# A change to a kernel

A Trainium2 kernel in raw Bass. Each change is traced through the code before it is run; then its result is given, and at the end why.

## The inputs

From the reference program:

~~~python
D_MODEL = 1024
BATCH = 1
SEQ = 512
DEPTH = 4
DEC_BATCH = 8
DEC_SEQ = 4
PAST_LEN = 256
PAGE_SIZE = 128
N_MIXERS = 3
N_HG_LAYERS = (DEPTH + 2) // 3
N_AT_LAYERS = (DEPTH + 1) // 3
N_RW_LAYERS = DEPTH // 3
HG_HEADS = 8
HG_DK = 128
HG_DV = D_MODEL // HG_HEADS
HG_FDIM = HG_HEADS * HG_DK
HG_CHUNK = 64
HG_F_MIN = 1e-30
AT_HEADS = 8
AT_HD = D_MODEL // AT_HEADS // 2
AT_QBLK = 128
SUBLN_EPS = 1e-5
RW_HEAD = 64
RW_HEADS = D_MODEL // RW_HEAD
RW_DECAY_LORA = 64
RW_AAA_LORA = 64
RW_GATE_LORA = 128
RW_GN_EPS = 64e-5
D_FF = 256 * ((8 * D_MODEL + 3 * 256 - 1) // (3 * 256))
RMS_EPS = 1e-6
kernel_name = 'hybrid_hgrn2_diffattn_rwkv7_decode_step'
~~~

The reference program's inputs, by name, type and shape:

~~~text
x_prompt: float32 [1, 512, 1024]
x_sample: float32 [8, 4, 1024]
cache_k: float32 [1, 20, 128, 8, 128]
cache_v: float32 [1, 20, 128, 8, 128]
page_table: int32 [8, 2]
state_hgrn: float32 [2, 8, 8, 128, 128]
state_rwkv: float32 [1, 8, 16, 64, 64]
state_shift: float32 [1, 8, 1024]
norm_mix: float32 [4, 1024]
norm_ffn: float32 [4, 1024]
final_norm: float32 [1024]
ffn_w_in: float32 [4, 1024, 5632]
ffn_w_out: float32 [4, 2816, 1024]
hg_w_in: float32 [2, 1024, 4096]
hg_lb_raw: float32 [4, 1024]
hg_norm: float32 [2, 1024]
hg_w_out: float32 [2, 1024, 1024]
at_w_in: float32 [1, 1024, 3072]
at_lam: float32 [1, 4, 64]
at_subln: float32 [1, 128]
at_w_out: float32 [1, 1024, 1024]
rw_mix: float32 [1, 6, 1024]
rw_w_rkv: float32 [1, 3, 1024, 1024]
rw_w0: float32 [1, 1024]
rw_w1: float32 [1, 1024, 64]
rw_w2: float32 [1, 64, 1024]
rw_a0: float32 [1, 1024]
rw_a1: float32 [1, 1024, 64]
rw_a2: float32 [1, 64, 1024]
rw_g1: float32 [1, 1024, 128]
rw_g2: float32 [1, 128, 1024]
rw_k_k: float32 [1, 1024]
rw_k_a: float32 [1, 1024]
rw_r_k: float32 [1, 16, 64]
rw_ln_w: float32 [1, 1024]
rw_ln_b: float32 [1, 1024]
rw_w_o: float32 [1, 1024, 1024]
~~~

## The kernel

This version passes the check below. Parts that the changes do not touch are left out, as marked.

~~~python
import math
from contextlib import ExitStack
import numpy as np
import concourse.bass as bass
from concourse import mybir
F32 = mybir.dt.float32
I32 = mybir.dt.int32
F32R = mybir.dt.float32r
ALU = mybir.AluOpType
ACT = mybir.ActivationFunctionType
AX = mybir.AxisListType
D = 1024
P = 128
KC = D // P
NP_TOK = 512
NB, TB = 8, 4
NS_TOK = NB * TB
NT = NP_TOK + NS_TOK
HALF = NT // 2
# ... lines 20 to 28 left out
NCH = NP_TOK // CH
LEVELS = 8
# ... lines 31 to 34 left out
HD = 64
# ... lines 36 to 38 left out
PAGES = 2
# ... lines 40 to 44 left out
V_W0, V_A0, V_KK, V_KA, V_RK, V_LNW, V_LNB, V_LB, V_SHIFT = 17, 18, 19, 20, 21, 22, 23, 24, 28
NV = 36
CONSTS = [("ident", P), ("ones", P), ("blocks", P), ("slopes", HEADS), ("bmask", NB),
# ... lines 48 to 60 left out
def constants():
    c = np.zeros((P, NCONST + NAT_CONST), np.float32)
    def put(name, a):
        o, w = CO[name]
        a = np.asarray(a, np.float32).reshape(-1, w)
        c[:a.shape[0], o:o + w] = a
    i = np.arange(P)
    put("ident", np.eye(P))
    put("ones", np.ones((P, P)))
    put("blocks", (i[:, None] // HD == i[None] // HD))
    put("slopes", np.tile(np.exp2(-8.0 * np.arange(1, HEADS + 1) / HEADS), (P, 1)))
    t = np.arange(NS_TOK)
# ... lines 73 to 78 stand in the diff
    r[NP_TOK::TB] = 0
    put("reset", np.tile(r, (P, 1)))
    s, u = np.arange(P)[:, None] % C2, np.arange(C2)[None]
    put("strict", s < u)
    put("incl", s <= u)
    row, key = np.arange(P)[:, None], np.arange(KEYS)[None]
    g, part, tt, new = row // NS_TOK, row % NS_TOK // TB, row % TB, key - PAST
    past = -(PAST + tt - key).astype(np.float64)
    bs = []
    for half in range(2):
        own = (new // TB == 4 * half + g) & (new % TB <= tt)
        both = np.where(key < PAST, past, np.where(own, -(tt - new % TB).astype(np.float64), NEG))
        bs.append(np.where(part < 2, both, 0.0))
    put("bs", np.concatenate(bs, 1))
    col = np.arange(P)[None]
    put("sel", (part < 2) & (col // NS_TOK == g) & (col % NS_TOK == tt))
    put("signs", np.concatenate([part == 0, part == 1], 1))
    j = np.arange(NP_TOK)[None] - (NP_TOK - P)
    q = np.arange(P)[:, None]
    put("dist", np.where(j <= q, -(q - j).astype(np.float64), NEG))
    lv = np.zeros((P, 6, 2, C2))
# ... lines 100 to 107 left out
    same = sb_ // TB == sa // TB
    up, low, inc = same & (sb_ < sa), same & (sb_ > sa), same & (sb_ <= sa)
    masks32 = np.zeros((P, 5 * NS_TOK))
# ... lines 111 to 133 left out
    def take(self, n):
        a = self.tensor[:, self.at:self.at + n]
        self.at += n
        assert self.at <= self.size, (self.at, self.size)
        return a
# ... lines 139 to 148 left out
def build(nc, T, depth=DEPTH):
    UB = unit_bases(depth)
    with ExitStack() as ctx:
        def sb(name, shape, dt=F32):
            return ctx.enter_context(nc.sbuf_tensor(name, shape, dt))
        S = Semaphores(nc, ctx)
# ... lines 155 to 160 left out
        rstd = sb("rstd", [P, NT])
# ... lines 162 to 166 left out
        scratch = sb("scratch", [P, 4])
# ... lines 168 to 174 left out
        PS = ctx.enter_context(nc.psum_tensor("ps", [P, 8, 512], F32))
# ... lines 176 to 179 left out
        def const(name, rows=P):
            o, w = CO[name]
            return consts[0:rows, o:o + w]
        def slot(k, c):
            return ring[:, k * SLOT + c * P:k * SLOT + (c + 1) * P]
        def acc(k):
            return PS[:, 2 * k:2 * k + 2, 0:HALF]
        def halves(ap):
            return ap.rearrange("p (a t) -> p a t", a=2)
        NCONST_LOADS = 5
        lamv = sb("lamv", [P, 4 * HD])
        pages = sb("pages", [1, NB * PAGES], I32)
        cell = sb("cell", [P, 64])
        ar = Arena(arena_r, SPLIT)
        hh, hl = (ar.take(KC * NT) for _ in range(2))
        wh = [ar.take(SLOT) for _ in range(2)]
        wl = [ar.take(SLOT) for _ in range(2)]
# ... lines 197 to 199 left out
        ar.at = shared
        ff_ah, ff_al = (ar.take(FU * NT) for _ in range(2))
# ... lines 202 to 205 left out
        ar = Arena(arena_t, ARENA)
        ar.take(ff_end)
        nm_acc = ar.take(NT)
# ... lines 209 to 221 stand in the diff
        ar.take(at_shared)
        at_q, at_k, at_v = (ar.take(NT) for _ in range(3))
        at_vt, at_vts = ar.take(NP_TOK), ar.take(P)
        at_rows = (NP_TOK, NP_TOK - P)
        at_sb = [H[:, 0:2 * NP_TOK], H[:, 2 * NP_TOK:2 * NP_TOK + 2 * at_rows[1]]]
        at_p = [[ar.take(w) for _ in range(2)] for w in at_rows]
# ... lines 228 to 233 left out
        at_kc, at_vc = ar.take(NB * PAGES * P), ar.take(NB * PAGES * P)
# ... lines 235 to 244 left out
        ar = Arena(arena_t, ARENA)
        ar.take(shared)
        rw_R, rw_K, rw_V = (ar.take(KC * NT) for _ in range(3))
        rw_hwa, rw_hg = ar.take(NT), ar.take(NT)
        rw_sh = ar.take(KC * 9)
        rw_ls, rw_lg = ([ar.take(P) for _ in range(2)] for _ in range(2))
        rw_lw = rw_R[:, 4 * NT:4 * NT + KC * 256]
        MW = N2 * C2
        rw_p, rw_bc, rw_kn, rw_pp, rw_rn, rw_k2, rw_be, rw_pi = (
            [b[:, n * NT:(n + 1) * NT] for b in (O, H)] for n in range(8))
        rw_y, rw_ml, rw_hv, rw_vx, rw_nx = ([b[:, 0:MW] for b in two] for two in (rw_k2, rw_be, rw_pi, rw_pp, rw_rn))
        rw_w = rw_ml
        ar = Arena(arena_t, ARENA)
# ... lines 258 to 265 left out
        rw_ms, rw_xs, rw_xts, rw_mls, rw_ys, rw_tms, rw_hvs, rw_wts, rw_ufm, rw_nutm = zip(*rw_small)
        out2 = (UB[LAYER_RW, "out"] + 2) % 4
        assert out2 < 3
        ar = Arena(ring, (out2 + 2) * SLOT)
        ar.take(out2 * SLOT)
        rw_st0, rw_st = ([ar.take(N2 * HD) for _ in range(2)] for _ in range(2))
        rw_sq = ar.take(NT)
# ... lines 273 to 286 left out
        def of_pair(area, h, t0=0, t1=NT):
            return area[:, h * NT + t0:h * NT + t1]
# ... lines 289 to 313 left out
        def _(sp):
# ... lines 315 to 420 left out
        def _(pe):
# ... lines 422 to 483 left out
            def hgrn(layer):
                L = "hg_"
                j = layer // 3
                before = ("dr_v", "dr_g", "dr_f", "dr_q")
                def project(h, first, last, head0=False):
                    for n in range(first, last):
# ... lines 490 to 492 left out
                            pe.wait_ge(S(L + "wl"), h * 4 + (KC * j + k + 1))
                        if head0 and k == 0:
                            pe.wait_ge(S(L + "hl"), 2 * KC * j + c + 1)
# ... lines 496 to 501 stand in the diff
                        if more:
                            project(h + 1, done[0], done[0] + n)
                            done[0] += n
                    ahead(3)
                    pe.wait_ge(S(L + "dr_v"), h + 1 + 1)
# ... lines 507 to 513 stand in the diff
                        if n:
                            ahead(2)
# ... lines 516 to 523 stand in the diff
                        mm.then_inc(S(L + "lvl_mm"), 1)
                        if not more and n:
                            out_block(0, n - 1)
                            if n > 1:
                                out_block(1, n - 2)
                    ahead(2)
                    if not more:
                        out_block(1, KC - 2)
# ... lines 532 to 538 stand in the diff
                    for c in range(NCH):
                        mm = pe.matmul(PS[:, 5, c * P:(c + 1) * P], hg_kt[:, c * P:(c + 1) * P],
                                       hg_vt[:, c * P:(c + 1) * P], start=True, stop=True)
# ... lines 542 to 549 stand in the diff
                    for c in range(NCH):
                        cs = slice(c * P, (c + 1) * P)
                        pe.matmul(PS[:, 4, cs], hg_vt[:, cs], hg_at[:, cs], start=True, stop=c == 0)
                        if c:
                            pe.matmul(PS[:, 4, cs], hg_s[:, (c - 1) * P:c * P], hg_qp[:, cs], start=False, stop=True)
                    pe.wait_ge(S(L + "s0_in"), h * 16 + 16)
                    pe.matmul(PS[:, 5, 0:NS_TOK], hg_vts[0:NS_TOK, :], hg_ats[0:NS_TOK, :], start=True, stop=False,
                              skip_group_check=True)
                    for b in range(NB):
                        bs = slice(b * TB, (b + 1) * TB)
                        mm = pe.matmul(PS[:, 5, bs], hg_s0[:, b * P:(b + 1) * P], hg_qp[:, NP_TOK + b * TB:NP_TOK + (b + 1) * TB],
                                       start=False, stop=b == NB - 1, skip_group_check=True)
# ... lines 562 to 600 left out
            def attention(layer):
                ident = const("ident")
                def keys(h, first, last, x_in=False):
# ... lines 604 to 613 left out
                def queries(h, first, last, head0=False):
# ... lines 615 to 643 left out
                def mix(h, more):
# ... lines 645 to 698 left out
                    pe.transpose(PS[0:NS_TOK, 1, 0:P], at_v[:, NP_TOK:NT], ident).then_inc(S("at_vt_mm"), 1)
# ... lines 700 to 702 left out
                    pe.wait_ge(S("at_kc_in"), (h + 1) * (16 * NB * PAGES))
# ... lines 704 to 735 left out
                    pe.wait_ge(S("at_vc_in"), (h + 1) * (16 * NB * PAGES))
                    for half in range(2):
# ... lines 738 to 740 left out
                        for pg in range(PAGES):
                            for g in range(4):
                                o, k0 = (half * PAGES + pg) * 16 + g * TB, ((4 * half + g) * PAGES + pg) * P
# ... lines 744 to 765 left out
            def rwkv(layer):
                base = UB[layer, "mix"]
                ident, blocks = const("ident"), const("blocks")
# ... lines 769 to 821 left out
                def key_norm(n, a):
                    pe.wait_ge(S("rw_prep_ev"), upto(PREP_EV, "kn_sq", n))
                    if n:
                        pe.wait_ge(S("rw_masked"), upto(MASKED, "smp", n - 1))
                    over_tokens(a, blocks, rw_rn[n % 2]).then_inc(S("rw_prep_mm"), 1)
# ... lines 827 to 836 left out
                def bonus(n, a):
# ... lines 838 to 840 left out
                    over_tokens(a, blocks, of_pair(rw_K, n)).then_inc(S("rw_prep_mm"), 1)
# ... lines 842 to 941 left out
                def sample_state(h):
                    s = h % 2
                    pe.wait_ge(S("rw_vx"), h + 1)
# ... lines 945 to 949 left out
                def mean(g):
# ... lines 951 to 953 left out
                    over_tokens(1, blocks, of_pair(rw_R, g)).then_inc(S("rw_gn_mm"), 1)
                def variance(g):
                    pe.wait_ge(S("rw_gn_ev"), upto(GN_EV, "sq", g))
                    over_tokens(1, blocks, rw_sq).then_inc(S("rw_gn_mm"), 1)
# ... lines 958 to 962 left out
                def pair(h):
                    s, n, g = h % 2, h + 1, h - 1
                    more, former = n < HEADS, g >= 0
# ... lines 966 to 1107 left out
        def _(act):
# ... lines 1109 to 1121 left out
            def hg_split(layer, h, n):
# ... lines 1123 to 1125 left out
                act.activation(wh[n % 2][:, 0:D], ring[:, k * SLOT:k * SLOT + D], ACT.Copy).then_inc(S("hg_wh"), 1)
            def at_split(layer, h, n):
                u = UB[layer, "mix"] + n
                act.wait_ge(S(f"slot_in{u % 4}"), h * 16 + 16 * (u // 4 + 1))
                act.activation(wh3[n][:, 0:D], ring[:, u % 4 * SLOT:u % 4 * SLOT + D], ACT.Copy).then_inc(S("at_wh"), 1)
            def rw_split(layer, n):
                u = UB[layer, "mix"] + n
                act.wait_ge(S(f"slot_in{u % 4}"), 16 * (u // 4 + 1))
                act.activation(wh[n % 2][:, 0:D], ring[:, u % 4 * SLOT:u % 4 * SLOT + D], ACT.Copy).then_inc(S("rw_wh"), 1)
# ... lines 1135 to 1158 left out
            def feed_forward(layer):
                base = UB[layer, "ff"]
                for s in range(2):
                    block0 = FC * layer + FU * s
                    def up(i, par, width, begin=False):
# ... lines 1164 to 1177 left out
                        act.activation(ff_ah[:, bass.ds((i * 2 + par) * NT, NT)], ff_gate[par], ACT.Copy).then_inc(S("ff_ah"), 1)
# ... lines 1179 to 1191 left out
            def hgrn(layer):
# ... lines 1193 to 1196 left out
                def raw(h, k, first=False):
# ... lines 1198 to 1201 left out
                    if k == 0:
                        act.wait_ge(S(L + "dr_f"), h + 1)
                        act.activation(hg_sgn, hg_sgp, ACT.Sigmoid, scale=-1.0)
                        act.activation(hg_sgp, hg_sgp, ACT.Sigmoid).then_inc(S(L + "ev_f"), 1)
                    if k == 1:
                        act.wait_ge(S(L + "dr_q"), h + 1)
                        act.activation(hg_qs, hg_qr, ACT.Sigmoid).then_inc(S(L + "ev_q"), 1)
                    if k == 3:
                        act.wait_ge(S(L + "dr_g"), h + 1 + 1)
                        act.activation(hg_gs, hg_gs, ACT.Sigmoid).then_inc(S(L + "ev_g"), 1)
# ... lines 1212 to 1218 stand in the diff
                    else:
                        for c in range(KC - 1):
# ... lines 1221 to 1227 stand in the diff
                    if not more:
                        high(L, V_HG + j, o3, hh, KC - 1)
                    act.wait_ge(S("norm_acc"), h + (sums(name_o) - j * HEADS))
# ... lines 1231 to 1248 left out
            def attention(layer):
# ... lines 1250 to 1254 left out
                def out_split(m):
# ... lines 1256 to 1258 left out
                    act.activation(wh[m % 2][:, 0:D], ring[:, u % 4 * SLOT:u % 4 * SLOT + D], ACT.Copy).then_inc(S("at_wh"), 1)
                def out_high(c):
                    act.activation(hh[:, c * NT:(c + 1) * NT], o3[:, c, :], ACT.Copy).then_inc(S("at_hh"), 1)
                def mix(h, more):
                    def probs(n):
                        keys = (NCH - n) * P
# ... lines 1265 to 1269 left out
                    def turned(n):
                        keys = (NCH - n) * P
# ... lines 1272 to 1274 left out
                        act.activation(at_at[n % 2][:, 0:keys], PS[:, 6, 0:keys], ACT.Copy).then_inc(S("at_pt_ev"), 1)
# ... lines 1276 to 1293 left out
                    act.activation(at_vts[0:NS_TOK, :], PS[0:NS_TOK, 1, 0:P], ACT.Copy).then_inc(S("at_vt_ev"), 1)
# ... lines 1295 to 1316 left out
                    act.activation(at_atn[0:NS_TOK, :], PS[0:NS_TOK, 6, 64:64 + 2 * P], ACT.Copy).then_inc(S("at_sat_ev"), 1)
# ... lines 1318 to 1340 left out
            def rwkv(layer):
                base = UB[layer, "mix"]
                root(norm_name(layer, "m"), 0)
                def high_part(src, c):
                    act.activation(hh[:, c * NT:(c + 1) * NT], of_pair(src, c), ACT.Copy).then_inc(S("rw_hh"), 1)
# ... lines 1346 to 1358 left out
                def key_root(n, a):
                    act.wait_ge(S("rw_prep_mm"), upto(PREP_MM, "kn", n))
                    act.activation(halves(rw_rn[n % 2]), acc(a), ACT.Sqrt).then_inc(S("rw_prep_ev"), 1)
                def decay(n, a):
# ... lines 1363 to 1365 left out
                    act.activation(halves(rw_p[n % 2]), acc(a), ACT.Sigmoid, bias=vec3[:, V_W0, n:n + 1]).then_inc(S("rw_prep_ev"), 1)
                def rate(n, a):
                    act.wait_ge(S("rw_prep_mm"), upto(PREP_MM, "a", n))
                    act.activation(halves(rw_be[n % 2]), acc(a), ACT.Sigmoid, bias=vec3[:, V_A0, n:n + 1]).then_inc(S("rw_prep_ev"), 1)
# ... lines 1370 to 1375 left out
                def matrix(n):
                    act.wait_ge(S("rw_mat_mm"), upto(MAT, "mt", n))
                    act.activation(rw_mt[n % 2], PS[:, 0, :], ACT.Copy).then_inc(S("rw_mt_ev"), 1)
# ... lines 1379 to 1388 left out
                def level(h, lv):
                    act.wait_ge(S("rw_y_mm"), 5 * h + lv)
                    act.activation(rw_y[h % 2], PS[:, 4, :], ACT.Copy).then_inc(S("rw_y_ev"), 1)
# ... lines 1392 to 1396 left out
                def sample_hw(h):
# ... lines 1398 to 1400 left out
                    act.activation(rw_wts[h % 2], PS[:, 5, 192:192 + NS_TOK], ACT.Copy).then_inc(S("rw_smp_ev"), 1)
                def sample_u(h):
                    act.wait_ge(S("rw_smp_mm"), upto(SMP_MM, "u", h))
                    act.activation(rw_ufm[h % 2], PS[:, 7, 0:NS_TOK], ACT.Copy).then_inc(S("rw_smp_ev"), 1)
# ... lines 1405 to 1409 left out
                def centre_square(g):
                    act.wait_ge(S("rw_oc"), g + 1)
                    act.wait_ge(S("rw_yb"), g)
                    act.activation(rw_sq, of_pair(rw_R, g), ACT.Square).then_inc(S("rw_gn_ev"), 1)
                def variance_root(g):
                    act.wait_ge(S("rw_gn_mm"), upto(GN_MM, "var", g))
                    act.activation(halves(rw_sq), acc(1), ACT.Sqrt, scale=1.0 / HD, bias=c_gn).then_inc(S("rw_gn_ev"), 1)
                def gates(g):
                    act.wait_ge(S("rw_gn_mm"), upto(GN_MM, "g", g))
                    act.activation(halves(of_pair(rw_V, g)), acc(0), ACT.Copy).then_inc(S("rw_gn_ev"), 1)
                def pair(h):
                    s, n, g = h % 2, h + 1, h - 1
                    more, former = n < HEADS, g >= 0
                    def state(c):
# ... lines 1424 to 1426 left out
                        act.activation(rw_st[s][:, c * HD:(c + 1) * HD], PS[:, 5, c * C2:c * C2 + HD], ACT.Copy).then_inc(S("rw_st"), 1)
# ... lines 1428 to 1449 left out
                    act.activation(rw_hv[s], PS[:, 6, :], ACT.Copy).then_inc(S("rw_hv_ev"), 1)
# ... lines 1451 to 1453 left out
                    act.activation(rw_nu[s], PS[:, 4, :], ACT.Copy, scale=-1.0).then_inc(S("rw_u0_ev"), 1)
                    act.wait_ge(S("rw_post_mm"), 2 * h + 2)
                    act.activation(rw_w[s], PS[:, 7, :], ACT.Copy).then_inc(S("rw_w_ev"), 1)
# ... lines 1457 to 1471 left out
                    act.activation(of_pair(rw_R, h, NP_TOK, NT), PS[:, 7, 128:128 + NS_TOK], ACT.Copy).then_inc(S("rw_o_ev"), 1)
                def out_split(m):
# ... lines 1474 to 1476 left out
                    act.activation(wh[m % 2][:, 0:D], ring[:, u % 4 * SLOT:u % 4 * SLOT + D], ACT.Copy).then_inc(S("rw_wh"), 1)
# ... lines 1478 to 1485 left out
                act.activation(halves(rw_hwa[0:HD, :]), PS[0:HD, 4:6, 0:HALF], ACT.Tanh).then_inc(S("rw_hidden"), 1)
                act.activation(halves(rw_hwa[HD:P, :]), PS[HD:P, 4:6, 0:HALF], ACT.Copy).then_inc(S("rw_hidden"), 1)
                unit(4)
                act.activation(halves(rw_hg), acc(3), ACT.Sigmoid).then_inc(S("rw_hidden"), 1)
# ... lines 1490 to 1549 left out
        def _(dve):
# ... lines 1551 to 1554 left out
            def add_squares(name, c):
                if c:
                    dve.wait_ge(S("norm_sq"), KC * nth(name) + c + 1)
                    dve.drain()
                    dve.tensor_tensor(nm_acc, nm_acc, nm_sq[c % 2], ALU.add).then_inc(S("norm_acc"), 1)
# ... lines 1560 to 1606 left out
            def feed_forward(layer):
                base = UB[layer, "ff"]
                for s in range(2):
                    block0 = FC * layer + FU * s
                    def up(i, par, width, begin=False):
# ... lines 1612 to 1623 left out
                        dve.tensor_tensor(halves(ff_lin[par]), acc(2 * par + 1), halves(rstd[:, :]), ALU.mult)
# ... lines 1625 to 1640 left out
                    for m in range(KC):
                        dve.wait_ge(S("unit_done"), base + n0 + m + 1)
                        xm = halves(X[:, m * NT:(m + 1) * NT])
                        dve.tensor_tensor(xm, xm, acc(2 + m % 2), ALU.add).then_inc(S("ff_x"), 1)
# ... lines 1645 to 1648 left out
            def hgrn(layer):
                L = "hg_"
                j = layer // 3
# ... lines 1652 to 1661 stand in the diff
                oml = lbt[:, 0:KC]
                dve.tensor_scalar(oml, lb, -1.0, 1.0, ALU.mult, ALU.add)
                hg_rest(layer, j * HEADS, 2)
# ... lines 1665 to 1670 left out
                def mix(h, more):
                    dve.tensor_copy(scratch[:, 1:2], lbt[:, bass.ds(h - j * HEADS, 1)])
                    dve.tensor_copy(scratch[:, 3:4], lbs[:, bass.ds(h + (layer - j) * KC, 1)])
                    dve.drain()
# ... lines 1675 to 1689 stand in the diff
                        dve.drain()
                        dve.wait_ge(S(L + "lvl_mm"), h * LEVELS + n + 1)
                        if n == 0:
                            dve.tensor_tensor(hg_qp, hg_q, hg_f, ALU.mult).then_inc(S(L + "lvl"), 1)
                        else:
# ... lines 1695 to 1697 left out
                            qv = hg_qp[:, 0:size].rearrange("p (m a b) -> p m a b", a=2, b=blk)
                            kv = hg_ks[:, 0:size].rearrange("p (m a b) -> p m a b", a=2, b=blk)
# ... lines 1700 to 1703 left out
                            dve.tensor_tensor(qv[:, :, 1, :], qv[:, :, 1, :],
                                              dv[:, :, 0:1].to_broadcast([P, m, blk]), ALU.mult)
                            dve.tensor_tensor(kv[:, :, 0, :], kv[:, :, 0, :],
# ... lines 1707 to 1712 stand in the diff
                                                PS[0:NS_TOK, 7 - n % 2, 0:NS_TOK])
                        cp = dve.copy_predicated(
                            hg_at.rearrange("p (c t) -> p c t", c=NCH),
                            hg_mask[:, n * P:(n + 1) * P].unsqueeze(1).to_broadcast([P, NCH, P]),
                            PS[:, 4 + n % 2, :].rearrange("p (c t) -> p c t", c=NCH))
                        if n == LEVELS - 1:
# ... lines 1719 to 1728 left out
                    for c in range(1, NCH):
                        dve.drain()
                        st = dve.scalar_tensor_tensor(hg_s[:, c * P:(c + 1) * P], hg_s[:, (c - 1) * P:c * P],
                                                      dprev[:, c:c + 1], PS[:, 5, c * P:(c + 1) * P], ALU.mult, ALU.add)
# ... lines 1733 to 1737 left out
                    dve.tensor_tensor(O[:, bass.ds((h - j * HEADS) * NT, NP_TOK)], PS[:, 4, :], hg_gs[:, 0:NP_TOK], ALU.mult)
                    dve.tensor_tensor(O[:, bass.ds((h - j * HEADS) * NT + NP_TOK, NS_TOK)], PS[:, 5, 0:NS_TOK],
                                      hg_gs[:, NP_TOK:NT], ALU.mult).then_inc(S(L + "out"), 1)
                    for b in range(NB):
                        bs = slice(b * P, (b + 1) * P)
# ... lines 1743 to 1751 left out
                    dve.tensor_tensor(nm_acc, nm_acc, nm_sq[0], ALU.add).then_inc(S("norm_acc"), 1)
# ... lines 1753 to 1756 left out
                for m in range(KC):
# ... lines 1758 to 1767 left out
                    dve.tensor_tensor(xm, xm, hg_f, ALU.add).then_inc(S(L + "x"), 1)
                    after_mixer(layer, m)
            def add_rows(L, h, base, d, accs, layer=None):
                if layer is not None:
                    ff_rest(layer, 0, 0, D)
                for m in range(KC):
# ... lines 1774 to 1778 left out
                    dve.tensor_tensor(xm, xm, acc(accs[m % len(accs)]), ALU.add).then_inc(S(L + "x"), 1)
# ... lines 1780 to 1786 left out
            def attention(layer):
# ... lines 1788 to 1808 left out
                def key_evict(h, first=False):
# ... lines 1810 to 1812 left out
                    dve.tensor_tensor(halves(at_k), acc(1), halves(rstd[:, :]), ALU.mult).then_inc(S("at_ev_k"), 1)
# ... lines 1814 to 1822 left out
                def mix(h, more):
                    def biased(n):
                        keys, par = (NCH - n) * P, n % 2
                        dve.wait_ge(S("at_score_mm"), h * NCH + n + 1)
                        sb_ = at_sb[par].rearrange("p (c k) -> p c k", c=2)[:, :, 0:keys]
                        dve.scalar_tensor_tensor(sb_, dist[:, NP_TOK - keys:].unsqueeze(1).to_broadcast([P, 2, keys]), c_slope,
                                                 PS[:, 4:6, 0:keys], ALU.mult, ALU.add).then_inc(S("at_scored"), 1)
# ... lines 1830 to 1833 left out
                    def mixed(n):
                        keys, par = (NCH - n) * P, n % 2
# ... lines 1836 to 1842 left out
                        dve.scalar_tensor_tensor(p0, p1, c_rl[par][:, 1:2], p0, ALU.mult, ALU.add).then_inc(S("at_mixed"), 1)
# ... lines 1844 to 1864 left out
                    dve.tensor_tensor(halves(at_v), acc(0), halves(rstd[:, :]), ALU.mult).then_inc(S("at_ev_v"), 1)
# ... lines 1866 to 1876 left out
                    dve.scalar_tensor_tensor(ss, at_const("bs").rearrange("p (c k) -> p c k", c=2), c_slope, PS[:, 4:6, 0:KEYS],
                                             ALU.mult, ALU.add).then_inc(S("at_scored"), 1)
# ... lines 1879 to 1901 left out
                    for n0, n1, bank in ((0, NCH, 7), (NCH, NCH + 2, 6)):
                        last = dve.tensor_tensor(at_os[:, n0 * P:n1 * P].rearrange("p (n v) -> p n v", v=P),
# ... lines 1904 to 1908 left out
                    else:
                        out_low(KC - 1)
                        for m in range(KC):
# ... lines 1912 to 1917 left out
                            dve.tensor_tensor(xm, xm, acc(m % 4), ALU.add).then_inc(S("at_x"), 1)
# ... lines 1919 to 1925 left out
            def rwkv(layer):
# ... lines 1927 to 1936 left out
                def gain(v, h):
                    return vec3[:, v, h:h + 1]
# ... lines 1939 to 1941 left out
                def low_part(src, k, c):
                    cs = slice(c * NT, (c + 1) * NT)
                    dve.wait_ge(S("rw_hh"), KC * k + c + 1)
                    dve.tensor_tensor(hl[:, cs], of_pair(src, c), hh[:, cs].bitcast(F32), ALU.subtract).then_inc(S("rw_hl"), 1)
                def keys(n):
                    dve.tensor_scalar(rw_kn[n % 2], of_pair(rw_K, n), gain(V_KK, n), None, ALU.mult).then_inc(S("rw_prep"), 1)
                def key_norm(n):
                    rn = rw_rn[n % 2]
                    dve.wait_ge(S("rw_prep_ev"), upto(PREP_EV, "kn_rt", n))
                    dve.tensor_scalar(rn, rn, 1e-12, None, ALU.max)
                    dve.drain()
                    dve.reciprocal(rn, rn)
# ... lines 1954 to 1980 left out
                def bonus(n, a):
                    dve.wait_ge(S("rw_prep_mm"), upto(PREP_MM, "bonus", n))
                    dve.tensor_tensor(halves(of_pair(rw_K, n)), acc(a), halves(of_pair(rw_V, n)), ALU.mult).then_inc(S("rw_prep"), 1)
# ... lines 1984 to 1986 left out
                def ends(n):
# ... lines 1988 to 1990 left out
                    for dst, src in ((rw_bc[s], rw_k2[s]), (rw_kn[s], rw_be[s])):
                        dve.tensor_tensor(chunks(dst[:, 0:NP_TOK], N2, C2), chunks(src[:, 0:NP_TOK], N2, C2),
                                          pc.to_broadcast([P, N2, C2]), ALU.mult)
                        last = dve.tensor_tensor(chunks(dst[:, NP_TOK:NT], NB, TB), chunks(src[:, NP_TOK:NT], NB, TB),
# ... lines 1995 to 2008 left out
                def masked(n, step, dst, bank, mask):
                    dve.wait_ge(S("rw_mat_mm"), upto(MAT, step, n))
                    dve.tensor_tensor(mat(dst), mat(PS[:, bank, :]), every(const(mask)), ALU.mult).then_inc(S("rw_masked"), 1)
                def sample_masked(n):
                    o = CO["masks32"][0]
                    dve.wait_ge(S("rw_mat_mm"), upto(MAT, "smp", n))
                    for rows in rw_rows:
                        last = dve.tensor_tensor(rw_ms[n % 2][rows, :], PS[rows, 1, 0:5 * NS_TOK], consts[rows, o:o + 5 * NS_TOK], ALU.mult)
# ... lines 2017 to 2029 left out
                def sample_second_level(h):
                    s = h % 2
                    dve.wait_ge(S("rw_smp_mm"), upto(SMP_MM, "xy", h))
                    for rows in rw_rows:
                        last = dve.tensor_tensor(rw_xts[s][rows, :], rw_xts[s][rows, :], PS[rows, 5, NS_TOK:2 * NS_TOK], ALU.subtract)
                    last.then_inc(S("rw_s_inv"), 1)
                def spread(dst, src):
                    rows = slice(0, HD + NS_TOK)
                    return dve.tensor_tensor(dst[rows, :].rearrange("p (b v) -> p b v", b=NB),
                                             src[rows, :].unsqueeze(1).to_broadcast([HD + NS_TOK, NB, HD]),
                                             const("bmask")[rows, :].unsqueeze(2).to_broadcast([HD + NS_TOK, NB, HD]), ALU.mult)
                def sample_state(h):
                    s = h % 2
                    st3 = rw_st0[s].rearrange("p (b v) -> p b v", b=NB)
                    dve.wait_ge(S("rw_dss_mm"), h + 1)
                    dve.tensor_tensor(st3, st3, chunk_ends(h)[1].to_broadcast([P, NB, HD]), ALU.mult)
                    dve.drain()
                    dve.tensor_tensor(rw_st0[s], rw_st0[s], PS[:, 5, :], ALU.add).then_inc(S("rw_state"), 1)
                def centred(g):
                    o = halves(of_pair(rw_R, g))
                    dve.wait_ge(S("rw_gn_mm"), upto(GN_MM, "mu", g))
                    dve.scalar_tensor_tensor(o, acc(1), -1.0 / HD, o, ALU.mult, ALU.add).then_inc(S("rw_oc"), 1)
                def normed(g):
                    o = of_pair(rw_R, g)
# ... lines 2054 to 2064 stand in the diff
                def pair(h):
                    s, n, g = h % 2, h + 1, h - 1
                    more, former = n < HEADS, g >= 0
# ... lines 2068 to 2075 left out
                    if more:
                        keys(n)
# ... lines 2078 to 2081 left out
                    update(1)
                    if former:
                        sample_state(g)
# ... lines 2085 to 2094 stand in the diff
                        decays(n)
                    update(4)
                    if former:
# ... lines 2098 to 2100 left out
                    eye, pc = every(const("eye64")), chunk_ends(h)[0]
                    dve.drain()
                    dve.tensor_tensor(mat(rw_at[s]), eye, pc.to_broadcast([P, N2, C2]), ALU.mult)
                    update(5)
                    if more:
                        operands(n)
                    dve.wait_ge(S("rw_gt_mm"), 2 * h + 1)
                    dve.tensor_tensor(rw_at[s], rw_at[s], PS[:, 7, :], ALU.subtract).then_inc(S("rw_at"), 1)
# ... lines 2109 to 2114 stand in the diff
                        normed(g)
                    if more:
# ... lines 2117 to 2123 stand in the diff
                        level_mask(n, 1).then_inc(S("rw_inv"), 1)
                    dve.wait_ge(S("rw_smp_ev"), upto(SMP_EV, "ut", h))
                    spread(rw_nx[s], rw_nutm[s]).then_inc(S("rw_vx"), 1)
# ... lines 2127 to 2133 left out
                def normed_input(c):
                    dve.scalar_tensor_tensor(h3[:, c, :], x3[:, c, :], vec3[:, V_MIX + layer, c:c + 1], rstd[:, :],
                                             ALU.mult, ALU.mult).then_inc(S("norm_h"), 1)
                normed_input(0)
                for c in range(KC):
# ... lines 2139 to 2143 left out
                    hs = h3[:, c, NP_TOK:NT].rearrange("p (b t) -> p b t", t=TB)
                    os_ = o3[:, c, NP_TOK:NT].rearrange("p (b t) -> p b t", t=TB)
                    dve.tensor_tensor(os_[:, :, 1:TB], hs[:, :, 0:TB - 1], hs[:, :, 1:TB], ALU.subtract)
                    dve.tensor_tensor(os_[:, :, 0], vec3[:, V_SHIFT:V_SHIFT + NB, c], hs[:, :, 0], ALU.subtract)
                    if c:
                        low_part(rw_K, 0, c - 1)
                    dve.drain()
                    mixed(0, rw_K, c).then_inc(S("rw_xm"), 1)
                low_part(rw_K, 0, KC - 1)
                sh = rw_sh.rearrange("p (c n) -> p c n", c=KC)
                dve.tensor_copy(sh[:, :, 0:1], h3[:, :, NP_TOK - 1:NP_TOK])
                dve.tensor_copy(sh[:, :, 1:9], h3[:, :, NP_TOK + TB - 1:NT:TB]).then_inc(S("rw_shift"), 1)
# ... lines 2156 to 2183 left out
                keys(0)
                rw_rest(layer, 18)
                key_norm(0)
# ... lines 2187 to 2205 left out
                sample_state(last)
                centred(last)
                out_rest(0)
# ... lines 2209 to 2214 stand in the diff
                low_part(rw_R, 3, KC - 1)
                for m in range(KC):
                    if m < KC - 2:
# ... lines 2218 to 2221 left out
                    xm = halves(X[:, m * NT:(m + 1) * NT])
                    dve.tensor_tensor(xm, xm, acc((0, 3, 1, 2)[m % 4]), ALU.add).then_inc(S("rw_x"), 1)
                    after_mixer(layer, m)
                dve.wait_ge(S("rw_sh_out"), 16)
            def lower_bounds():
# ... lines 2227 to 2233 left out
                dve.tensor_tensor(lbs[:, :].rearrange("p (l c) -> p l c", l=4), raw.rearrange("p (l c) -> p l c", l=4),
                                  mx.unsqueeze(1).to_broadcast([P, 4, KC]), ALU.subtract).then_inc(S("col_dve"), 1)
                dve.wait_ge(S("col_act"), 1)
                dve.tensor_tensor(sm, lbs[:, 0:KC], lbs[:, KC:2 * KC], ALU.add)
                for n in (2, 3):
                    dve.drain()
                    dve.tensor_tensor(sm, sm, lbs[:, n * KC:(n + 1) * KC], ALU.add)
# ... lines 2241 to 2243 left out
                dve.tensor_tensor(lbs[:, :].rearrange("p (l c) -> p l c", l=4), lbs[:, :].rearrange("p (l c) -> p l c", l=4),
                                  rs.unsqueeze(1).to_broadcast([P, 4, KC]), ALU.mult)
                dve.drain()
                dve.memset(lbs[:, 0:KC], 0.0)
                for n in (2, 3):
                    dve.drain()
                    dve.tensor_tensor(lbs[:, n * KC:(n + 1) * KC], lbs[:, n * KC:(n + 1) * KC],
                                      lbs[:, (n - 1) * KC:n * KC], ALU.add)
                dve.drain()
            dve.memset(scratch[:, 0:1], RMS_EPS)
            dve.wait_ge(S("x_in0"), 48)
            for c in range(KC):
                if c < 2:
                    hg_rest(0, 0, c)
                low("hg_", 0, V_MIX, x3, hh, hl, c)
                add_squares("n0m", c)
# ... lines 2260 to 2265 left out
            dve.reciprocal(rstd[:, 0:NT // 4], rstd[:, 0:NT // 4]).then_inc(S("fin_r"), 1)
# ... lines 2267 to 2271 left out
        def _(pool):
# ... lines 2273 to 2369 left out
    rows = [a["norm_mix"], a["norm_ffn"], a["final_norm"][None], a["hg_norm"], a["rw_mix"][0]]
# ... lines 2371 to 2437 left out
~~~

## The check

Each version is built for the chip and then run in the instruction-level simulator with its race detector on. The run must end, and the outputs must be finite and agree with the reference within bounds. A version can fail by a data race, a semaphore race, a deadlock, NaN or inf, wrong values, a read of memory that it has not written, or a refusal by the build. The simulator fills memory that was never written with NaN and refuses most reads of bytes that still belong to an earlier tile. The race detector takes semaphore waits and drains, with what follows from them, as order. Queue order serves between TensorE's matmuls and transposes, except in the row-tile case below; on another engine it does not order a compute instruction's write after an earlier compute instruction's read, whatever the distance. It also counts as data races, when nothing orders them, two engines on one PSUM bank and 32-partition quadrant, reads included; two matmuls from different row tiles of one tiling mode into one bank and quadrant; and two Pool instructions in which different Q7 cores both read or both write the same 16 partitions, the cores being counted from each operand's start partition. A wait on an engine's compute instruction covers its earlier compute instructions. Most reads of SBUF or PSUM bytes last written under another tensor's name are refused, padding included.

## Change 1, to the kernel above

~~~diff
--- before.py
+++ after.py
@@ -73,6 +73,7 @@
     bmask = np.zeros((P, NB))
     for i0 in (0, HD):
         bmask[i0:i0 + NS_TOK] = t[:, None] // TB == np.arange(NB)[None]
+    bmask[NS_TOK:2 * NS_TOK, 0:NB // 2] = t[:, None] // TB == NB // 2 + np.arange(NB // 2)[None]
     put("bmask", bmask)
     r = np.ones(NT)
     r[:NP_TOK:C2] = 0
@@ -209,13 +210,14 @@
         nm_sq = [ar.take(NT) for _ in range(2)]
         ar = Arena(arena_t, ARENA)
         ar.take(shared)
-        hg_sgp, hg_sgn, hg_qs, hg_qr, hg_v, hg_gs = (ar.take(NT) for _ in range(6))
-        hg_f, hg_q, hg_qp, hg_ks = (ar.take(NT) for _ in range(4))
+        hg_sgp, hg_sgn, hg_qs, hg_qr = (ar.take(NT) for _ in range(4))
+        hg_v, hg_gs = ar.take(NT + NS_TOK), ar.take(NT)
+        hg_f, hg_q, hg_qp, hg_ks = (ar.take(w) for w in (NT, NT, NT, NT + NS_TOK))
         hg_d = ar.take(NT)
         hg_at, hg_ats = ar.take(NP_TOK), ar.take(NS_TOK)
         hg_vt, hg_vts = ar.take(NP_TOK), ar.take(P)
         hg_kt, hg_kts = ar.take(NP_TOK), ar.take(P)
-        hg_vx = ar.take(NB * P)
+        hg_vx = ar.take(NB // 2 * P)
         hg_s = ar.take(NCH * P)
         hg_s0 = ar.take(NB * P)
         ar = Arena(arena_t, ARENA)
@@ -496,6 +498,11 @@
                         mm = block_product(k % 2, k % 2, c, hh, hl, c == 0, c == KC - 1)
                         if c == KC - 1:
                             mm.then_inc(S("unit_done"), 1)
+                def level_tiles(n):
+                    if n == LEVELS - 1:
+                        return [((0, P // 2), (P // 2, P))]
+                    w = max(NS_TOK, 1 << n)
+                    return [((t, t + w), (t, t + w)) for t in range(0, P, w)]
                 def mix(h, more):
                     done = [0]
                     def ahead(n):
@@ -507,7 +514,7 @@
                     pe.wait_ge(S(L + "state"), h + 1)
                     for c in range(NCH):
                         pe.transpose(PS[:, 6, c * P:(c + 1) * P], hg_v[:, c * P:(c + 1) * P], const("ident"))
-                    pe.transpose(PS[0:NS_TOK, 7, 0:P], hg_v[:, NP_TOK:NT], const("ident")).then_inc(S(L + "vt_mm"), 1)
+                    pe.transpose(PS[0:2 * NS_TOK, 7, 0:P], hg_v[:, NP_TOK:NT + NS_TOK], const("ident")).then_inc(S(L + "vt_mm"), 1)
                     ahead(3)
                     pe.wait_ge(S(L + "vt_ev"), h + 1)
                     for n in range(LEVELS):
@@ -516,8 +523,10 @@
                         pe.wait_ge(S(L + "lvl"), h * (LEVELS + 1) + n + 1)
                         q = hg_q if n == 0 else hg_qp
                         for c in range(NCH):
-                            mm = pe.matmul(PS[:, 4 + n % 2, c * P:(c + 1) * P], hg_ks[:, c * P:(c + 1) * P],
-                                           q[:, c * P:(c + 1) * P], start=True, stop=True)
+                            for keys, queries in level_tiles(n):
+                                k0, k1, q0, q1 = (c * P + t for t in keys + queries)
+                                mm = pe.matmul(PS[keys[0]:keys[1], 4 + n % 2, q0:q1], hg_ks[:, k0:k1], q[:, q0:q1],
+                                               start=True, stop=True)
                         if n <= 2:
                             mm = pe.matmul(PS[0:NS_TOK, 7 - n % 2, 0:NS_TOK], hg_ks[:, NP_TOK:NT],
                                            q[:, NP_TOK:NT], start=True, stop=True)
@@ -532,7 +541,7 @@
                     pe.wait_ge(S(L + "lvl"), (h + 1) * (LEVELS + 1))
                     for c in range(NCH):
                         pe.transpose(PS[:, 6, c * P:(c + 1) * P], hg_ks[:, c * P:(c + 1) * P], const("ident"))
-                    pe.transpose(PS[0:NS_TOK, 7, 0:P], hg_ks[:, NP_TOK:NT], const("ident")).then_inc(S(L + "kt_mm"), 1)
+                    pe.transpose(PS[0:2 * NS_TOK, 7, 0:P], hg_ks[:, NP_TOK:NT + NS_TOK], const("ident")).then_inc(S(L + "kt_mm"), 1)
                     ahead(1)
                     pe.wait_ge(S(L + "kt_ev"), h + 1)
                     pe.wait_ge(S(L + "at"), h + 1)
@@ -542,8 +551,8 @@
                     mm.then_inc(S(L + "kv_mm"), 1)
                     pe.wait_ge(S(L + "vx"), h + 1)
                     for g in range(2):
-                        mm = pe.matmul(PS[:, 6 + g, :], hg_kts[0:NS_TOK, :], hg_vx[0:NS_TOK, g * 512:(g + 1) * 512],
-                                       start=True, stop=True)
+                        rows = slice(g * NS_TOK, (g + 1) * NS_TOK)
+                        mm = pe.matmul(PS[:, 6 + g, :], hg_kts[rows, :], hg_vx[rows, :], start=True, stop=True)
                     mm.then_inc(S(L + "kvs_mm"), 1)
                     ahead(3)
                     pe.wait_ge(S(L + "s"), h + 1)
@@ -1212,7 +1221,7 @@
                 def mix(h, more):
                     act.wait_ge(S(L + "vt_mm"), h + 1)
                     act.activation(hg_vt, PS[:, 6, :], ACT.Copy)
-                    act.activation(hg_vts[0:NS_TOK, :], PS[0:NS_TOK, 7, 0:P], ACT.Copy).then_inc(S(L + "vt_ev"), 1)
+                    act.activation(hg_vts[0:2 * NS_TOK, :], PS[0:2 * NS_TOK, 7, 0:P], ACT.Copy).then_inc(S(L + "vt_ev"), 1)
                     if more:
                         raw(h + 1, 0)
                         raw(h + 1, 1)
@@ -1221,7 +1230,7 @@
                             high(L, V_HG + j, o3, hh, c)
                     act.wait_ge(S(L + "kt_mm"), h + 1)
                     act.activation(hg_kt, PS[:, 6, :], ACT.Copy)
-                    act.activation(hg_kts[0:NS_TOK, :], PS[0:NS_TOK, 7, 0:P], ACT.Copy).then_inc(S(L + "kt_ev"), 1)
+                    act.activation(hg_kts[0:2 * NS_TOK, :], PS[0:2 * NS_TOK, 7, 0:P], ACT.Copy).then_inc(S(L + "kt_ev"), 1)
                     if more:
                         raw(h + 1, 2)
                     act.wait_ge(S(L + "out"), h + 1 + 1)
@@ -1652,10 +1661,13 @@
                 name_o = norm_name(layer, "o")
                 base = UB[layer, "mix"] - 4 * HEADS * j
                 def evict(h, k):
-                    dst, drained = ((hg_sgp, "dr_f"), (hg_qr, "dr_q"), (hg_v, "dr_v"), (hg_gs, "dr_g"))[k]
+                    dst, drained = ((hg_sgp, "dr_f"), (hg_qr, "dr_q"), (hg_v[:, 0:NT], "dr_v"), (hg_gs, "dr_g"))[k]
                     dve.drain()
                     dve.wait_ge(S("unit_done"), h * 4 + (base + k + 1))
-                    dve.tensor_tensor(halves(dst), acc(k % 2), halves(rstd[:, :]), ALU.mult).then_inc(S(L + drained), 1)
+                    last = dve.tensor_tensor(halves(dst), acc(k % 2), halves(rstd[:, :]), ALU.mult)
+                    if k == 2:
+                        last = dve.tensor_tensor(hg_v[:, NT:NT + NS_TOK], PS[:, 1, HALF - NS_TOK:HALF], rstd[:, NP_TOK:NT], ALU.mult)
+                    last.then_inc(S(L + drained), 1)
                 dve.memset(hg_at, 0.0)
                 dve.memset(hg_ats, 0.0)
                 lb = lbs[:, layer * KC:(layer + 1) * KC]
@@ -1675,15 +1687,15 @@
                     dve.wait_ge(S(L + "ev_f"), h + 1)
                     dve.wait_ge(S(L + "ev_q"), h + 1)
                     dve.tensor_scalar(hg_f, hg_sgp, scratch[:, 1:2], scratch[:, 3:4], ALU.mult, ALU.add)
-                    dve.tensor_scalar(hg_ks, hg_sgn, scratch[:, 1:2], None, ALU.mult)
+                    dve.tensor_scalar(hg_ks[:, 0:NT], hg_sgn, scratch[:, 1:2], None, ALU.mult)
                     dve.tensor_tensor(hg_q, hg_qs, hg_qr, ALU.mult)
                     dve.drain()
                     dve.tensor_scalar(hg_f, hg_f, F_MIN, None, ALU.max).then_inc(S(L + "lvl"), 1)
                     dve.wait_ge(S(L + "vt_ev"), h + 1)
                     dve.tensor_tensor(
-                        hg_vx[0:NS_TOK, :].rearrange("p (b v) -> p b v", b=NB),
-                        hg_vts[0:NS_TOK, :].unsqueeze(1).to_broadcast([NS_TOK, NB, P]),
-                        const("bmask", NS_TOK).unsqueeze(2).to_broadcast([NS_TOK, NB, P]),
+                        hg_vx[0:2 * NS_TOK, :].rearrange("p (b v) -> p b v", b=NB // 2),
+                        hg_vts[0:2 * NS_TOK, :].unsqueeze(1).to_broadcast([2 * NS_TOK, NB // 2, P]),
+                        const("bmask", 2 * NS_TOK)[:, 0:NB // 2].unsqueeze(2).to_broadcast([2 * NS_TOK, NB // 2, P]),
                         ALU.mult).then_inc(S(L + "vx"), 1)
                     dprev, doff = hg_f, 0
                     for n in range(LEVELS):
@@ -1707,6 +1719,8 @@
                                               dv[:, :, 1:2].to_broadcast([P, m, blk]), ALU.mult).then_inc(S(L + "lvl"), 1)
                             if n == 2:
                                 ds_ = dn[:, NP_TOK // 4:NT // 4]
+                            if n == 3:
+                                dve.tensor_copy(hg_ks[:, NT:NT + NS_TOK], hg_ks[:, NP_TOK:NT])
                             dprev = dn
                         if n <= 2:
                             dve.copy_predicated(hg_ats[0:NS_TOK, :], hg_mask[0:NS_TOK, n * P:n * P + NS_TOK],
@@ -2054,11 +2068,11 @@
                     dve.wait_ge(S("rw_gn_ev"), upto(GN_EV, "rt", g))
                     dve.reciprocal(rw_sq, rw_sq)
                     dve.drain()
-                    dve.tensor_tensor(o, o, rw_sq, ALU.mult)
-                    dve.drain()
-                    dve.tensor_scalar(o, o, gain(V_LNW, g), gain(V_LNB, g), ALU.mult, ALU.add)
-                    dve.drain()
-                    dve.tensor_tensor(o, o, of_pair(rw_K, g), ALU.add)
+                    dve.scalar_tensor_tensor(o, o, gain(V_LNW, g), rw_sq, ALU.mult, ALU.mult)
+                def gated(g):
+                    o = of_pair(rw_R, g)
+                    dve.drain()
+                    dve.scalar_tensor_tensor(o, o, gain(V_LNB, g), of_pair(rw_K, g), ALU.add, ALU.add)
                     dve.drain()
                     dve.wait_ge(S("rw_gn_ev"), upto(GN_EV, "g", g))
                     dve.tensor_tensor(o, o, of_pair(rw_V, g), ALU.mult).then_inc(S("rw_yb"), 1)
@@ -2085,10 +2099,12 @@
                     sample_first_level(h)
                     next_mask(2)
                     update(2)
+                    if more:
+                        key_norm(n)
                     next_mask(3)
-                    if more:
-                        key_norm(n)
                     update(3)
+                    if g >= 1:
+                        gated(g - 1)
                     sample_second_level(h)
                     next_mask(4)
                     if more:
@@ -2109,6 +2125,7 @@
                     dve.wait_ge(S("rw_gt_mm"), 2 * h + 2)
                     r = of_pair(rw_R, h, 0, NP_TOK)
                     dve.tensor_tensor(r, r, PS[:, 6, :], ALU.subtract).then_inc(S("rw_rd"), 1)
+                    spread(rw_vx[s], rw_tms[s][:, 0:HD])
                     if more:
                         bonus(n, 1)
                     if former:
@@ -2117,7 +2134,8 @@
                         first_level(n)
                         ends(n)
                         masked(n, "zkt", rw_zkt[n % 2], 2, "strict")
-                    spread(rw_vx[s], rw_tms[s][:, 0:HD])
+                    elif former:
+                        gated(g)
                     if more:
                         dve.drain()
                         dve.wait_ge(S("rw_mat_mm"), upto(MAT, "smp", n))
@@ -2209,6 +2227,7 @@
                 for c in range(2):
                     low_part(rw_R, 3, c)
                 normed(last)
+                gated(last)
                 for c in range(2, KC - 1):
                     low_part(rw_R, 3, c)
                 out_rest(1)
~~~

### Trace

1. Hunks in order.
- `bmask`: rows 32..63, columns 0..3 gain a pattern.
- Arena: `hg_v`, `hg_ks` grow by 32 columns; `hg_vx` shrinks from 1024 to 512.
- PE `level_tiles`; level matmuls split into tiles in banks 4/5.
- PE transposes into `PS[0:64, 7]`; ACT copies of 64 rows into `hg_vts`, `hg_kts`.
- PE sample state matmuls use `rows` 0..31 into bank 6, 32..63 into bank 7.
- DVE `evict` k == 2: second read of bank 1, which now carries `dr_v`.
- DVE `hg_ks[:, 0:NT]`; `hg_vx` on 64 rows; a copy into the `hg_ks` tail at n == 3.
- RWKV DVE: `normed` split into `normed` and `gated`; `key_norm(n)` and `spread(rw_vx...)` moved; `gated` called at three places.

2. Level tiles: is every PSUM byte that the DVE names written? NT = 544, HALF = 272, NCH·P = 512. For n = 0..5, w = 32: four diagonal 32×32 blocks per chunk, output partitions 0, 32, 64, 96. For n = 6, w = 64: two diagonal blocks. For n = 7: partitions 0..63, columns 64..127 of each chunk. The reader is `dve.copy_predicated(hg_at..., hg_mask[:, n*P:(n+1)*P]..., PS[:, 4 + n % 2, :]...)`, which names the whole bank. The off-diagonal blocks are no longer written at that level. Earlier printed writers: bank 4 at n = 0, head 0, layer 0 has none in `hgrn`, whose `block_product(k % 2, ...)` goes to `acc(0)`/`acc(1)`, banks 0..3. So on the first head the access pattern covers 3/4 of bank 4 that no printed line has written; bank 5 at n = 1 likewise. The prologue of PE (lines 422 to 483) is left out. The predicate discards those elements, so NaN there would not land in `hg_at`. Whether the covered but unselected bytes count as a read is the open risk; all bytes lie under the single name `ps`, so the other-name refusal does not apply.

3. Do the tiles cover what the masks select? Level n scales `qv[:, :, 1, :]` and `kv[:, :, 0, :]` in groups of 2·blk; with eight levels over 128 tokens, blk = 2^(n-1), group 2^n: n = 5 gives 32, n = 6 gives 64, inside w. For n = 7 keys 0..63 meet queries 64..127, exactly the single tile. The line that sets `blk` is left out. All these matmuls contract over partitions 0..127, so they are column tiles of one row tile; the Trainium skill, page PSUM — Partial Sum Buffer, allows column tiles in one bank and warns only of row tiles. Each has `start=True`, clearing bits and not data. The increment of `lvl_mm` stays on the last `mm`, count h·8 + n + 1 unchanged.

4. State matmuls from two row tiles. g = 0 reads rows 0..31 and writes bank 6; g = 1 reads rows 32..63 and writes bank 7: different banks, so the pair does not collide. The previous PE write to bank 7 is the `kt` transpose, and `pe.wait_ge(S(L + "kt_ev"), h + 1)` follows ACT's wait on `kt_mm`, so it is complete. After `s`, PE writes bank 4 and bank 5; the rows 0..31 matmul into bank 5 was there before. Inside a layer the next write to bank 7 is head h+1's `vt` transpose, behind `pe.wait_ge(S(L + "state"), h + 1)`, the increment of the DVE reader of banks 6/7, whose wait on `o_mm` is in lines left out. Both operands start at partition 32, as a row tile needs.

5. Values of `hg_vx`. Rows 0..31, columns 0..3 of `bmask` select batches 0..3; rows 32..63 select batches 4..7 (t // 4 == 4 + b). Rows 32..63 of `hg_vts`, `hg_kts` must repeat the sample tokens: the transposes read columns 512..575, tail 544..575. Bank 7 then holds batches 4..7 as before. RWKV `spread` reads `bmask` rows 0..95, so rows 32..63 go from 0 to a 0/1 pattern; in rows 48..63 of `rw_nx`, `rw_vx` one block each now carries src instead of 0·src. Those rows were already read and finite; their consumers (`sample_state` on PE) are left out, and `rw_rows` work on 32-row groups.

6. Tail of `hg_v`. k = 2 uses `acc(0)`, banks 0..1; bank 1 columns 240..271 are tokens 512..543, matched by `rstd[:, NP_TOK:NT]`. One PSUM input, legal. `dr_v` moves to the later instruction and covers the earlier, so both the transpose wait and the bank-reuse wait (`before`) include the new read. The overwrite of the tail after PE's transpose: `evict(h+1, 2)` waits `unit_done`, raised by matmuls PE issues after that transpose.

7. Tail of `hg_ks`. The copy at n = 3 reads columns 512..543, last written at n = 2 (`ds_` is taken there); `dve.drain()` at the head of n = 3 orders it. Levels 3..7 write `[0:size]`, the prompt part. PE's transpose waits `lvl` ≥ (h+1)·9, raised at n = 7, later than the copy. The previous head's transpose of the tail: DVE waits `lvl_mm` ≥ h·8 + 4, from matmuls after it. Next head's `tensor_scalar(hg_ks[:, 0:NT]...)` overwrites what the copy read, with the drains of n = 4..7 between. The arena shrinks by 448 columns net.

8. `gated` counts. HEADS pairs h = 0..7, g = h-1. `normed(g)` runs in pair g+1. `gated(g-1)`: pair 2 gives 0, pair 7 gives 5; `elif former` belongs to `if more:`, so pair 7 gives `gated(6)`; the tail gives `gated(7)`. Eight increments of `rw_yb`, in order 0..7, each after its `normed`. Algebra: (o·lnw)·rstd, then (o + lnb) + K, then ·V, as before. `gated` opens with a drain.

9. The later `rw_yb`. ACT `centre_square(g)` has `act.wait_ge(S("rw_yb"), g)`, met by `gated(g-1)`, and overwrites `rw_sq`; `normed(g-1)` read `rw_sq` before that on DVE, so the wait covers it. `gated(g-1)` is now in pair h = g+1, after `update(3)`. `centred(g)` sits after `update(4)` under `if former:` by position, and `centre_square(g)` also waits `rw_oc` ≥ g+1 from it, so `rw_yb` ≥ g is raised earlier on DVE than `rw_oc`: no new cycle. `gated(g-1)` waits for `gates(g-1)`, formerly awaited one pair earlier. For the last: `centre_square(7)` needs 7, given by `gated(6)` in pair 7. `low_part(rw_R, 3, c)` follows ACT's `high_part`, whose waits are left out.

10. Moved calls. `key_norm(n)` now precedes `next_mask(3)`; it waits ACT `kn_rt`, from PE `kn`; a cycle needs PE to wait on mask 3 before `kn`, and the PE pair order is left out. `spread(rw_vx[s], rw_tms[s]...)` moves ahead of `bonus`, `first_level`, `masked`, losing their waits; its source `rw_tms` and the previous reader of `rw_vx` are covered only if earlier waits reach them. `sample_state(g)` waits `rw_dss_mm` ≥ h, which covers the reader from pair h-2; the writer of `rw_tms` is not printed.

11. Weighing. No printed line shows a certain fault. The riskiest new access is the whole-bank `copy_predicated` over partly written banks 4/5, closed for values by its mask; next the row-tile write to bank 7, closed by `kt_ev` and `state`; then the earlier `spread`. A pass is the forecast, with an unwritten-PSUM read and a race as the main alternatives.

Verdict before the run: it passes the check (chance of passing: 62 in 100).

### Result

The version read memory that it had not written, or went out of bounds.

~~~text
RuntimeError: Attempt to read data for psum tensor ps (id: 1) accessed memory that's partially uninitialized
~~~

## Trying a fix

Step 2 named this fault as its open risk: the message's psum tensor `ps` is partially uninitialized because the whole-bank `copy_predicated` counts as reading masked bytes too. This repair limits each read to the blocks in `level_tiles(n)`; zeroing banks beforehand would rest on left-out bank users.

~~~diff
--- before.py
+++ after.py
@@ -287,4 +287,9 @@
         rw_heads = (slice(0, HD), slice(HD, P))
         rw_rows = (slice(0, NS_TOK), slice(HD, HD + NS_TOK))
+        def level_tiles(n):
+            if n == LEVELS - 1:
+                return [((0, P // 2), (P // 2, P))]
+            w = max(NS_TOK, 1 << n)
+            return [((t, t + w), (t, t + w)) for t in range(0, P, w)]
         def of_pair(area, h, t0=0, t1=NT):
             return area[:, h * NT + t0:h * NT + t1]
@@ -499,9 +504,4 @@
                         if c == KC - 1:
                             mm.then_inc(S("unit_done"), 1)
-                def level_tiles(n):
-                    if n == LEVELS - 1:
-                        return [((0, P // 2), (P // 2, P))]
-                    w = max(NS_TOK, 1 << n)
-                    return [((t, t + w), (t, t + w)) for t in range(0, P, w)]
                 def mix(h, more):
                     done = [0]
@@ -1726,8 +1726,11 @@
                             dve.copy_predicated(hg_ats[0:NS_TOK, :], hg_mask[0:NS_TOK, n * P:n * P + NS_TOK],
                                                 PS[0:NS_TOK, 7 - n % 2, 0:NS_TOK])
-                        cp = dve.copy_predicated(
-                            hg_at.rearrange("p (c t) -> p c t", c=NCH),
-                            hg_mask[:, n * P:(n + 1) * P].unsqueeze(1).to_broadcast([P, NCH, P]),
-                            PS[:, 4 + n % 2, :].rearrange("p (c t) -> p c t", c=NCH))
+                        for keys, queries in level_tiles(n):
+                            rows, cols = slice(*keys), slice(*queries)
+                            shape = [keys[1] - keys[0], NCH, queries[1] - queries[0]]
+                            cp = dve.copy_predicated(
+                                hg_at[rows, :].rearrange("p (c t) -> p c t", c=NCH)[:, :, cols],
+                                hg_mask[rows, n * P + queries[0]:n * P + queries[1]].unsqueeze(1).to_broadcast(shape),
+                                PS[rows, 4 + n % 2, :].rearrange("p (c t) -> p c t", c=NCH)[:, :, cols])
                         if n == LEVELS - 1:
                             cp.then_inc(S(L + "at"), 1)
~~~

Matmuls and copies now take their blocks from one list, so each PSUM byte read was written at that level. Operands of a copy share their start partition, and `cp` ends as the last copy, so a completion attached to it covers the earlier ones. The remaining risks are a mask reaching outside its block, and the RWKV half, which the first error may have hidden: the moved `spread` and the new rows of `bmask`. A pass is likelier than not. Chance of passing: 73 in 100.

The patched version passed the check.

The pass confirms that the refused read was the whole-bank copy; the patched version was not run on a chip. The patch cures the fault: each copy into `hg_at` now reads only bytes that its level's matmuls wrote. No order is added. Given up is one copy per level: 27 per head instead of 8. The lines that build `hg_mask` and set `blk` are left out, so that no mask selects an element outside its block rests on the values that agreed in this run. The RWKV hunks pass with the rest, but no run tested them alone.

## Why change 1 failed

The rule comes from the check and the message: a `copy_predicated` read whose access pattern covers unwritten bytes is refused, whatever the mask selects. Before the change, the matmuls into `PS[:, 4 + n % 2, c * P:(c + 1) * P]` filled every byte first. The Trainium skill, page PSUM — Partial Sum Buffer, says bytes that a matmul does not write keep old, readable data, so on a chip likely only stale, unselected elements were read.

The trace in hindsight. Step 2 found the place and its count holds: "the access pattern covers 3/4 of bank 4 that no printed line has written". It left the question open: "Whether the covered but unselected bytes count as a read is the open risk". Step 11 ranked it the riskiest new access, but set it aside with "closed for values by its mask". The mask settles the values alone; step 11 kept an unwritten-PSUM read only as an alternative to its forecast of a pass.

The check lists "a read of memory that it has not written" as a failure of its own, apart from NaN and wrong values. The first such read in program order is at level 0 of the first head, though the message names neither level nor head. No printed writer covers it, so it should have set the forecast to a failure by a read of unwritten memory.

The other suspicions, the row-tile write to bank 7 and the earlier `spread`, stand unchanged in the patched version, so the check raises neither. Step 2's sentence that the off-diagonal blocks are no longer written does not hold at n = 7: the one block written there, keys 0..63 against queries 64..127, lies off the diagonal.

To carry over. When a change shrinks matmul outputs to sub-tiles of a PSUM bank while the reader still names the whole bank, find a writer for every named byte before the first trip. A predicate mask protects the values, but the check still refuses a read of bytes that were never written.
